# A change to a kernel

A Trainium2 kernel in raw Bass. Each change is traced through the code before it is run; then its result is given, and at the end why.

## The inputs

From the reference program:

~~~python
D_MODEL = 2048
BATCH = 1
SEQ = 256
DEPTH = 1
CONV_WIDTH = D_MODEL // 2
CONV_K = 3
HEAD_DIM = 128
ATTN_WIDTH = D_MODEL // 2
N_HEADS = ATTN_WIDTH // HEAD_DIM
D_FF = 4 * D_MODEL
BLOCK_Q = 128
EPS = 1e-6
SPLIT_SIZES = (CONV_WIDTH, CONV_WIDTH, CONV_WIDTH,
               ATTN_WIDTH, ATTN_WIDTH, ATTN_WIDTH,
               N_HEADS, D_MODEL, D_MODEL)
IN_COLS = sum(SPLIT_SIZES)
SPLIT_POINTS = tuple(int(v) for v in np.cumsum(SPLIT_SIZES)[:-1])
MIX_WIDTH = D_MODEL
ATTN_WIDTH_2 = MIX_WIDTH // 2
ATTN_HEADS = ATTN_WIDTH_2 // HEAD_DIM
POOL_WIDTH = MIX_WIDTH - ATTN_WIDTH_2
POOL_WINDOWS = (2, 4, 8, 16)
POOL_GROUPS = len(POOL_WINDOWS)
POOL_GROUP_WIDTH = POOL_WIDTH // POOL_GROUPS
IN_WIDTH = 3 * ATTN_WIDTH_2 + POOL_WIDTH
MOBA_BLOCK = 256
MOBA_TOPK = 3
Q_CHUNK = 64
REL_BUCKETS = 32
REL_MAX_DIST = 1024
D_FF_2 = 256 * ((8 * D_MODEL // 3 + 255) // 256)
CONV_WIDTH_2 = 3
NEG = -1e30
_drawn_inputs = setup_inputs
def setup_inputs(seed=0):
    out = dict(first_inputs(seed))
    for name, value in second_inputs(seed + 1).items():
        if name != "x":
            out[name + "_2"] = value
    return out
def setup_inputs(seed=0):
    import zlib
    import numpy as np
    out = dict(_drawn_inputs(seed))
    spreads = {}
    factors = {'b_gate': 8.0,
     'g_mlp': 3.001,
     'attn_norm_g_2': 4.535,
     'q_norm_g_2': 8.0,
     'k_norm_g_2': 8.0,
     'ffn_norm_g_2': 4.358,
     'conv_b_2': 8.0}
    for name, (base, spread) in spreads.items():
        noise = np.random.default_rng([zlib.crc32(name.encode()), seed]).standard_normal(out[name].shape)
        drawn = base * np.exp(spread * noise) if base else spread * noise
        out[name] = __import__('jax').numpy.asarray(drawn.astype(out[name].dtype))
    for name, factor in factors.items():
        out[name] = (out[name] * factor).astype(out[name].dtype)
    return out
~~~

## The kernel

This version passes the check below. Parts that the changes do not touch are left out, as marked.

~~~python
import concourse.bass as bass
from concourse import mybir
from contextlib import ExitStack
P = 128
T = 256
D = 2048
NKC = D // P
CW = 1024
FF2 = 5632
FT = FF2 // P
EPS = 1e-6
SCALE = 128.0 ** -0.5
NR = 5
NS = 5
AHEAD = NS - 1
UNIT = 1024
C_ID, C_J, C_TRI, C_ONE, C_M, C_IC = 0, 128, 256, 384, 512, 768
C_N = 832
class Queue:
    def __init__(self, sem):
        self.sem, self.n, self.prog, self.seen = sem, 0, [], {}
    def wait(self, deps):
        for d in deps:
            if d is None:
                continue
            if isinstance(d, list):
                self.wait(d)
                continue
            sem, value = d
            if self.seen.get(id(sem), 0) < value:
                self.seen[id(sem)] = value
                self.prog.append(("wait", sem, value))
    def do(self, method, *args, after=(), inc=True, chain=False, **kw):
        self.wait(after)
        if chain:
            self.wait([self.now])
        self.prog.append(("op", method, args, kw, (self.sem, 1) if inc else None))
        if inc:
            self.n += 1
        return self.now
    def dma(self, method, out, in_, sem, after=(), **kw):
        self.wait(after)
        self.prog.append(("op", method, (out, in_), kw, (sem, 16)))
    def step(self, method, *args, after=(), **kw):
        return self.do(method, *args, after=after, chain=True, **kw)
    @property
    def now(self):
        return (self.sem, self.n)
    def play(self, eng):
        for step in self.prog:
            if step[0] == "wait":
                eng.wait_ge(step[1], step[2])
            else:
                ins = step[1](*step[2], **step[3])
                if step[4]:
                    ins.then_inc(*step[4])
def build(nc, io):
    f32, f32r = mybir.dt.float32, mybir.dt.float32r
    ALU, AF, AX = mybir.AluOpType, mybir.ActivationFunctionType, mybir.AxisListType.X
    add, sub, mul, mx = ALU.add, ALU.subtract, ALU.mult, ALU.max
    ctx = ExitStack()
    with ctx:
        def sb(name, shape, dt=f32, c=ctx):
            return c.enter_context(nc.sbuf_tensor(name, shape, dt))
        def sem(name):
            return ctx.enter_context(nc.semaphore(name))
        RAW = sb("RAW", [P, NR, UNIT])
        WH = sb("WH", [P, NS, UNIT], f32r)
        WL = sb("WL", [P, NS, UNIT], f32r)
        XT = sb("XT", [P, 2, D])
        XHL = sb("XHL", [P, NKC, 2 * T], f32r)
        TA = sb("TA", [P, 4, T])
        TB = sb("TB", [P, 4, 272])
        TC = sb("TC", [P, 4, 272])
        PB = sb("PB", [P, 4, 384])
        PT = sb("PT", [P, 4, 384])
        VEC = sb("VEC", [P, 512])
        CONST = sb("CONST", [P, C_N])
        RB = sb("RB", [P, T])
        SM = sb("SM", [P, 128])
        NC = sb("NC", [P, 64])
        DG = sb("DG", [P, 2, P])
        SQ = sb("SQ", [P, 512])
        with ExitStack() as c:
            Q1 = sb("Q1", [P, 8, T], c=c)
            K1 = sb("K1", [P, 8, T], c=c)
            V1 = sb("V1", [P, 2, 1024], c=c)
            SEL = sb("SEL", [40, 8, P], f32r, c=c)
            CR = sb("CR", [40, T], f32r, c=c)
            LF2 = sb("LF2", [P, 2, 40], c=c)
            FTR = sb("FTR", [16, T], c=c)
        with ExitStack() as c:
            sb("QKpad", [P, 4096], c=c)
            OH = sb("OH", [32, 512], c=c)
            RELT = sb("RELT", [32, 8], c=c)
            ER = sb("ER", [8, 384], c=c)
            VR = sb("VR", [P, 4, P], c=c)
        with ExitStack() as c:
            sb("SQpad", [P, 2048], c=c)
            SQA = sb("SQA", [P, 4, T], c=c)
            SQB = sb("SQB", [P, 4, T], c=c)
        MHL = sb("MHL", [P, NKC, 2 * T], f32r)
        with ExitStack() as c:
            sb("QK2pad", [P, 4096], c=c)
            GF = sb("GF", [P, D], c=c)
        with ExitStack() as c:
            Q2 = sb("Q2", [P, 8, T], c=c)
            K2 = sb("K2", [P, 8, T], c=c)
            V2 = sb("V2", [P, 2, 1024], c=c)
            BIAS = sb("BIAS", [P, 8, T], c=c)
        AHL = sb("AHL", [P, 8, 2 * T], f32r)
        CHL = sb("CHL", [P, 8, 2 * T], f32r)
        PS = ctx.enter_context(nc.psum_tensor("PS", [P, 8, 512], f32))
        ERD = nc.dram_tensor("er_scratch", [8, 384], f32).ap()
        ID = CONST[:, C_ID:C_ID + P]
        ONE = CONST[:, C_ONE:C_ONE + P]
        M = CONST[:, C_M:C_M + T]
        s_raw = [sem(f"s_raw{i}") for i in range(NR)]
        s_x = [sem(f"s_x{i}") for i in range(5)]
        s_id, s_gm = sem("s_id"), sem("s_gm")
        s_vr = sem("s_vr")
        s_const = sem("s_const")
        s_rel = sem("s_rel")
        s_er = sem("s_er")
        s_wp = sem("s_wp")
        s_gf = sem("s_gf")
        s_out = [sem("s_out0"), sem("s_out1")]
        PE = Queue(sem("s_pe"))
        V = Queue(sem("s_dve"))
        A = Queue(sem("s_act"))
        SP = Queue(None)
        mm, tt, ts = nc.tensor.matmul, nc.vector.tensor_tensor, nc.vector.tensor_scalar
        stt = nc.vector.scalar_tensor_tensor
        act = nc.scalar.activation
        def over4(ap, n=4):
            return ap[:, None, :].to_broadcast([P, n, ap.shape[-1]])
        units = []
        w1 = io["w_in"][0]
        w2 = io["w_in_2"][0]
        made = {}
        def stream(w, row0, kcs, col0, ncols, per):
            key = (w.tensor.name, w.offset, row0, tuple(kcs), col0, ncols)
            if key not in made:
                made[key] = []
                for i in range(0, len(kcs), per):
                    r = row0 + kcs[i] * P
                    src = w[r:r + per * P, col0:col0 + ncols].rearrange("(k p) n -> p k n", p=P)
                    units.append((src, per, ncols))
                    made[key].append((len(units) - 1, kcs[i:i + per]))
            return made[key]
        def weight_order():
            k16, k8 = list(range(NKC)), list(range(8))
            def put(w, ks, col, row0=0):
                stream(w, row0, ks, col, 512, 2)
# ... lines 155 to 166 left out
            for g in range(4):
                put(io["w_mix_out"][0], k16, 512 * g)
            for seg in range(4):
                for g in range(4):
                    put(io["w_ff1"][0], k16, 2048 * seg + 512 * g)
                for g in range(4):
                    put(io["w_ff2"][0], k16, 512 * g, 2048 * seg)
            for c in (0, 1024, 512, 1536, 3072, 3584):
                put(w2, k16, c)
# ... lines 176 to 182 left out
            for what, si, g in FFN2:
                if what == "gate":
                    put(io["w_up_2"][0], k16, 512 * g)
                elif what == "val":
                    put(io["w_up_2"][0], k16, FF2 + 512 * g)
                else:
                    g0, g1 = SEGS[si]
                    put(io["w_down_2"][0], list(range(4 * (g1 - g0))), 512 * g, 512 * g0)
# ... lines 191 to 193 left out
        SEGS = ((0, 3), (3, 7), (7, 11))
# ... lines 195 to 203 left out
        WO_ORDER = [8, 9, 10, 11, 0, 1, 2, 3, 12, 13, 14, 15, 4, 5, 6, 7]
        POOL_AT = (8, 14)
# ... lines 206 to 208 left out
        def wview(buf, u):
            _, per, n = units[u]
            return buf[:, u % (NR if buf is RAW else NS), 0:per * n].rearrange("p (k n) -> p k n", k=per)
        def paired(u):
            return WH[:, u % NS, 0:NKC * 16].rearrange("p (k n) -> p k n", k=NKC)
        def load_to(u):
            while state["load"] <= min(u, len(units) - 1):
                i = state["load"]
                SP.dma(nc.sync.dma_start, wview(RAW, i), units[i][0], s_raw[i % NR], after=[raw_free.get(i - NR)])
                state["load"] += 1
        def split_to(u):
# ... lines 220 to 231 left out
        free = [[], []]
# ... lines 233 to 235 left out
        tk = {}
        def later(gen):
            pending.append(gen)
        def pump():
            if pending:
                try:
                    next(pending[0])
                except StopIteration:
                    pending.pop(0)
                    evac_done[0] = V.now
        def flush():
            while pending:
                pump()
        def need(key, d=None):
            d = tk if d is None else d
            while key not in d:
                assert pending, key
                pump()
            return d[key]
        def side():
            s = turn[0]
            while free[s] is None:
                assert pending
                pump()
            PE.wait([free[s]])
            free[s] = None
            return s, 4 * s
        def take():
            s, b = side()
            turn[0] ^= 1
            return s, b
        def feature_item(parts, src, tok, mid=(), small=False):
            s, b = side() if small else take()
            mid = dict(mid)
            for n, (u, kcs, banks, first, last) in enumerate(parts):
                split_to(u)
                PE.wait([split_done[u]])
                h, l = wview(WH, u), wview(WL, u)
                for k, kc in enumerate(kcs):
                    PE.wait([need(kc, tok)])
                    for j, bank in enumerate(banks):
                        st = first and k == 0
                        en = last and k == len(kcs) - 1
                        PE.do(mm, PS[:, b + bank, :], h[:, k, j * P:(j + 1) * P], src[:, kc, :],
                              start=st, stop=False, inc=False)
                        end = j == len(banks) - 1 and k == len(kcs) - 1
                        t = PE.do(mm, PS[:, b + bank, 0:T], l[:, k, j * P:(j + 1) * P], src[:, kc, 0:T],
                                  start=False, stop=en, inc=end)
                hl_free[u] = t
                split_to(u + AHEAD)
                pump()
                pump()
                if n in mid:
                    for fn in mid[n]:
                        fn()
            if not small:
                flush()
            return s, b, t
        def f_item():
            (u, kcs), = stream(w1, 0, ALLK, C0["f"], 8, 16)
            s, b = take()
            split_to(u)
            PE.wait([split_done[u]])
            for kc in kcs:
                t = PE.do(mm, PS[0:16, b, :], paired(u)[:, kc, :], XHL[:, kc, :], start=kc == 0, stop=kc == NKC - 1,
                          inc=kc == NKC - 1)
            hl_free[u] = t
            split_to(u + AHEAD)
            def rest():
                tk["ft"] = V.step(nc.vector.tensor_reduce, FTR[:], PS[0:16, b, :].rearrange("p (h t) -> p t h", h=2),
                                  AX, add, after=[t])
                free[s] = [tk["ft"]]
                yield
            later(rest())
        def wide(w, row0, kcs, col0):
            st = stream(w, row0, kcs, col0, 512, 2)
            return [(u, k, range(4), i == 0, i == len(st) - 1) for i, (u, k) in enumerate(st)]
        def token_item(units_, src, tok, n, mid=(), at=None):
            s, b = at or take()
            mid = dict(mid)
            total = sum(len(k) for _, k in units_)
            seen = 0
            for i, (u, kcs) in enumerate(units_):
                split_to(u)
                PE.wait([split_done[u]])
                h, l = wview(WH, u), wview(WL, u)
                for k, kc in enumerate(kcs):
                    PE.wait([need(kc, tok)])
                    seen += 1
                    for tb in range(2):
                        xh = src[:, kc, tb * P:(tb + 1) * P]
                        xl = src[:, kc, T + tb * P:T + (tb + 1) * P]
                        o = PS[:, b + tb, 0:n]
                        PE.do(mm, o, xh, h[:, k, :], start=seen == 1, stop=False, inc=False)
                        PE.do(mm, o, xh, l[:, k, :], start=False, stop=False, inc=False)
                        t = PE.do(mm, o, xl, h[:, k, :], start=False, stop=seen == total,
                                  inc=tb == 1 and k == len(kcs) - 1)
                hl_free[u] = t
                split_to(u + AHEAD)
                pump()
                pump()
                if i in mid:
                    for fn in mid[i]:
                        fn()
            flush()
            return s, b, t
        def fold(s, b, t):
            a = A.step(nc.scalar.copy, TA[:], PS[:, b:b + 4, T:2 * T], after=[t, evac_done[0]])
            v = V.step(tt, TA[:], TA[:], PS[:, b:b + 4, 0:T], add, after=[a])
            free[s] = [v]
            return v
        def fold_scaled(it, r, rt):
            v = fold(*it)
            yield
            v = V.step(tt, TA[:], TA[:], over4(r), mul, after=[v, rt])
            yield
            return v
        def split4(dst, c0, after, tok):
            a = A.step(act, dst[:, c0:c0 + 4, 0:T], TA[:], AF.Copy, after=after)
            v = V.step(tt, dst[:, c0:c0 + 4, T:2 * T], TA[:], dst[:, c0:c0 + 4, 0:T].bitcast(f32), sub, after=[a])
            for c in range(4):
                tok[c0 + c] = v
        def split_gain(dst, c, src, col, after):
            a = A.do(act, dst[:, c, 0:T], src, AF.Copy, scale=VEC[:, col:col + 1], after=after)
            return V.do(stt, dst[:, c, T:2 * T], src, VEC[:, col:col + 1], dst[:, c, 0:T].bitcast(f32), mul, sub,
                        after=[a])
        def rsqrt(dst, ms, tmp, t):
            a = A.step(act, dst, ms, AF.Ln, after=[t])
            a = A.step(act, dst, dst, AF.Exp, scale=-0.5, after=[a])
            v = V.step(tt, tmp, dst, dst, mul, after=[a])
            yield
            v = V.step(tt, tmp, tmp, ms, mul, after=[v])
            v = V.step(ts, tmp, tmp, -0.5, 1.5, mul, add, after=[v])
            yield
            return V.step(tt, dst, dst, tmp, mul, after=[v])
        SUM1, SUM2 = NC[:, 0:8], NC[:, 8:16]
        MS, MS2, TMP = NC[:, 16:18], NC[:, 18:20], NC[:, 20:22]
        R = {n: NC[:, 24 + 2 * i:26 + 2 * i] for i, n in enumerate(("r1", "r2", "rf", "r3", "r4"))}
        def squares(sums, g, n, t):
            for tb in range(2):
                a = A.step(act, SQ[:, 0:n], XT[:, tb, n * g:n * g + n], AF.Square,
                           accum_out=sums[:, 4 * tb + g:4 * tb + g + 1], after=[t])
            return a
        def mean_square(dst, sums, t, eps, k=4):
            v = V.step(nc.vector.tensor_reduce, dst, sums.rearrange("p (b g) -> p b g", b=2)[:, :, 0:k], AX, add,
                       after=[t])
            return V.step(ts, dst, dst, 1.0 / D, eps, mul, add, after=[v])
        def diagonal(key, t):
            for tb in range(2):
                v = V.step(ts, DG[:, tb, :], ID, R[key][:, tb:tb + 1], None, mul, after=[t, spread_read[0]])
            return v
        def norm_columns(key, skey, k=4):
            t = need(skey)
            def rest():
                v = mean_square(MS, SUM1, t, EPS, k)
                v = yield from rsqrt(R[key], MS, TMP, v)
                tk[key, "column"] = v
                tk[key, "diagonal"] = diagonal(key, v)
                yield
            later(rest())
        spread_read = [None]
        def spread_item(key):
            t = need((key, "diagonal"))
            s, b = side()
            PE.wait([t])
            for tb in range(2):
                e = PE.do(mm, PS[:, b, tb * P:(tb + 1) * P], ONE, DG[:, tb, :], start=True, stop=True, inc=tb == 1)
            spread_read[0] = e
            def rest():
                tk[key] = V.step(nc.vector.tensor_copy, RB[:], PS[:, b, 0:T], after=[e])
                free[s] = [tk[key]]
                yield
            later(rest())
        def split_bank(dst, c, ps, col, after, tok):
            a = [A.do(act, dst[:, c + i, 0:T], ps[:, T * i:T * i + T], AF.Copy, scale=VEC[:, col + i:col + i + 1],
                      after=after) for i in range(2)][-1]
            for i in range(2):
                tok[c + i] = V.do(stt, dst[:, c + i, T:2 * T], ps[:, T * i:T * i + T], VEC[:, col + i:col + i + 1],
                                  dst[:, c + i, 0:T].bitcast(f32), mul, sub, after=[a])
            return tok[c + 1]
        def turn_x_item(g, gain, tok):
            t = need(("x", g))
            s, b = side()
            PE.wait([t])
            for i in range(4):
                for tb in range(2):
                    o = (i % 2) * T + tb * P
                    e = PE.do(nc.tensor.transpose, PS[:, b + i // 2, o:o + P],
                              XT[:, tb, 512 * g + P * i:512 * g + P * i + P], ID, inc=i == 3 and tb == 1)
            def rest():
                for n in range(2):
                    c = 4 * g + 2 * n
                    v = split_bank(XHL, c, PS[:, b + n, :], gain + c, [e], tok)
                    yield
                free[s] = [v]
                tk["turned", g] = v
            later(rest())
        def v_evac(it, key, dst, col0, rc, extra=None):
            s, b, t = it
            for tb in range(2):
                a = A.do(act, dst[:, tb, col0:col0 + 512], PS[:, b + tb, :], AF.Copy, scale=R[rc][:, tb:tb + 1],
                         after=[t, tk[rc, "column"], extra])
            free[s] = [a]
            tk[key] = a
            yield
        def proj_evac(it, key, dst, c0, rkey, scale=1.0, extra=None):
            v = fold(*it)
            yield
            tk[key] = V.step(stt, dst[:, c0:c0 + 4, :], TA[:], scale, over4(RB[:]), mul, mul,
                             after=[v, tk[rkey], extra])
            yield
# ... lines 447 to 465 left out
        def turn_item(key, pkey):
            pt = need(pkey)
            s, b = side()
            PE.wait([pt])
            for h in range(4):
                for dst, src in ((0, 256), (128, 0), (256, 128)):
                    e = PE.do(nc.tensor.transpose, PS[:, b + h, dst:dst + P], PB[:, h, src:src + P], ID,
                              inc=h == 3 and dst == 256)
            pb_free[0] = e
            def rest():
                a = A.step(nc.scalar.copy, PT[:], PS[:, b:b + 4, 0:384], after=[e, pt_free[0]])
                free[s] = [a]
                tk[key] = a
                yield
            later(rest())
        def pv_item(h0, vv, dst, keys, tok):
            after = [need(k) for k in keys]
            s, b = side()
            PE.wait([after])
            for h in range(4):
                c = (h0 + h) * P
                PE.do(mm, PS[:, b + h, 0:T], vv[:, 0, c:c + P], PT[:, h, 0:T], start=True, stop=False, inc=False)
                e = PE.do(mm, PS[:, b + h, P:T], vv[:, 1, c:c + P], PT[:, h, T:384], start=False, stop=True,
                          inc=h == 3)
            pt_free[0] = e
            def rest():
                a = A.step(act, dst[:, h0:h0 + 4, 0:T], PS[:, b:b + 4, 0:T], AF.Copy, after=[e])
                v = V.step(tt, dst[:, h0:h0 + 4, T:2 * T], PS[:, b:b + 4, 0:T],
                           dst[:, h0:h0 + 4, 0:T].bitcast(f32), sub, after=[a])
                free[s] = [v]
                for h in range(4):
                    tok[h0 + h] = v
                yield
            later(rest())
        def residual_evac(it, g, key=None, scaled=None):
            s, b, t = it
            x4 = XT[:, :, 512 * g:512 * g + 512]
            if scaled:
                for tb in range(2):
                    v = V.step(stt, XT[:, tb, 512 * g:512 * g + 512], XT[:, tb, 512 * g:512 * g + 512],
                               R[scaled][:, tb:tb + 1], PS[:, b + tb, :], mul, add,
                               after=[t, tk[scaled, "column"]])
            else:
                v = V.step(tt, x4, x4, PS[:, b:b + 2, :], add, after=[t])
            free[s] = [v]
            tk["x", g] = v
            yield
# ... lines 513 to 516 left out
        xd = io["x"][0].rearrange("(t p) n -> p t n", p=P)
        A.dma(nc.scalar.dma_start, CONST[:, 0:P], io["const"][:, 0:P], s_id)
        A.dma(nc.scalar.dma_start, VR[0:16, 0, :], io["g_mix"].rearrange("a (r c) -> (a r) c", c=P), s_gm)
        x_piece = [0, 1, 2, 2, 3, 3, 4, 4]
        for i, (c0, c1) in enumerate(((0, 256), (256, 512), (512, 1024), (1024, 1536), (1536, 2048))):
            SP.dma(nc.sync.dma_start, XT[:, :, c0:c1], xd[:, :, c0:c1], s_x[i])
        load_to(NR - 1)
        SP.dma(nc.sync.dma_start, CONST[:, P:C_N], io["const"][:, P:C_N], s_const)
        def table(name):
            A.prog.append(("op", nc.scalar.preload_act_table_set, (name,), {}, None))
        LN_EXP, LN, SIG = "natural_log_exp_and_others", "natural_log", "sigmoid_and_others"
        G_MIX, G_MLP, G_FIN, G_AT2, G_FF2, B_GATE, P_SC, Q_G, K_G = 0, 16, 32, 48, 64, 80, 112, 120, 121
        CONV1, CB2 = 128, 152
        def cw2(j, t):
            n = j * 88 + t
            return 256 + n if n < 256 else 240 + n - 256
        def rows(ap):
            return ap.rearrange("a (r c) -> (a r) c", c=P)
        c2 = rows(io["conv_w_2"][0])
        loads = [(16, rows(io["g_mlp"])), (32, io["g_final"].rearrange("(r c) -> r c", c=P)),
# ... lines 537 to 540 left out
        for at, src in loads:
            r = at % P
            SP.dma(nc.sync.dma_start, VR[r:r + src.shape[0], at // P, :], src, s_vr)
        vr_t = (s_vr, 16 * len(loads))
        table(LN_EXP)
        SP.dma(nc.sync.dma_start, SM[:, 64:72], io["b_f"].to_broadcast([P, 8]), s_rel)
        SP.dma(nc.sync.dma_start, RELT[:], io["rel_bias_2"].rearrange("h b -> b h"), s_rel,
              allow_slow_non_contiguous=True)
        SP.dma(nc.sync.dma_start, OH[:], io["onehot"], s_rel)
        rel_t = (s_rel, 48)
        def vec_item():
            s, b = side()
            PE.wait([(s_const, 16), vr_t])
            for g, n in enumerate((122, 120, 128, 128)):
                t = PE.do(nc.tensor.transpose, PS[:, b, g * P:g * P + n], VR[0:n, g, :], ID[0:n, 0:n], inc=g == 3)
            V.step(nc.vector.tensor_copy, VEC[:, 16:122], PS[:, b, 16:122], after=[t])
            V.step(nc.vector.tensor_copy, VEC[:, 128:248], PS[:, b, 128:248])
            v = V.step(nc.vector.tensor_copy, VEC[:, 256:512], PS[:, b, 256:512])
            free[s] = [v]
        ALLK = list(range(NKC))
        K8 = list(range(8))
        xtok = {}
        pend = []
        PE.wait([(s_id, 16)])
        for u in range(8):
            if u == 1:
                PE.wait([(s_gm, 16)])
                t = PE.do(nc.tensor.transpose, PS[:, 7, 0:16], VR[0:16, 0, :], ID[0:16, 0:16])
                gm_t = V.do(nc.vector.tensor_copy, VEC[:, 0:16], PS[:, 7, 0:16], after=[t])
            PE.wait([(s_x[x_piece[u]], 16), gm_t if u == 7 else None])
            for c in range(2):
                for tb in range(2):
                    e = PE.do(nc.tensor.transpose, PS[:, u, c * T + tb * P:c * T + (tb + 1) * P],
                              XT[:, tb, (2 * u + c) * P:(2 * u + c + 1) * P], ID, inc=c == 1 and tb == 1)
            pend.append(e)
        first = wide(w1, 0, ALLK, C0["q"])
        for u in range(8):
            v = split_bank(XHL, 2 * u, PS[:, u, :], G_MIX + 2 * u, [pend[u], gm_t], xtok)
            free[u // 4] = [v]
            if u < NS:
                split_to(u)
        def first_squares():
            for g in range(4):
                tk["sum", 0] = squares(SUM1, g, 512, (s_x[4], 16))
                yield
            tk["sum"] = tk["sum", 0]
        later(first_squares())
        def w1_item(name, half=0, mid=()):
            return feature_item(wide(w1, 0, ALLK, C0[name] + 512 * half), XHL, xtok, mid)
        def rel_item():
            s, b = side()
            PE.wait([rel_t])
            e = PE.do(mm, PS[0:8, b, 0:384], RELT[:], OH[:, 0:384], start=True, stop=True)
            v = V.step(nc.vector.tensor_copy, ER[:], PS[0:8, b, 0:384], after=[e])
            free[s] = [v]
            A.dma(nc.scalar.dma_start, ERD, ER[:], s_er, after=[v])
        er_t = (s_er, 16)
        it = feature_item(first, XHL, xtok, {4: [lambda: norm_columns("r1", "sum")], 7: [lambda: spread_item("r1")]})
        later(proj_evac(it, "q0", Q1, 0, "r1", SCALE))
        it = w1_item("k", 0, {2: [vec_item], 3: [rel_item]})
        later(proj_evac(it, "k0", K1, 0, "r1"))
        V.step(tt, SEL[:], ID[0:40, 0:8, None].to_broadcast([40, 8, P]), ID[0:40, 32:40, None].to_broadcast([40, 8, P]),
               add, after=[(s_id, 16)])
        V.step(tt, SM[0:16, 88:96], ID[0:16, 0:8], ID[0:16, 8:16], add)
        lf_zero = V.step(nc.vector.memset, LF2[:], 0.0)
        f_item()
        Z, AB, MN = SM[:, 40:56], SM[:, 72:88], SM[:, 24:40]
        def log_f_item():
            t = need("ft")
            s, b = side()
            PE.wait([t, lf_zero])
            for tb in range(2):
                e = PE.do(mm, PS[:, b, 8 * tb:8 * tb + 8], FTR[:, tb * P:(tb + 1) * P], SM[0:16, 88:96],
                          start=True, stop=True, inc=tb == 1)
            def rest():
                for tb in range(2):
                    v = V.step(stt, Z[:, 8 * tb:8 * tb + 8], PS[:, b, 8 * tb:8 * tb + 8], R["r1"][:, tb:tb + 1],
                               SM[:, 64:72], mul, add, after=[e, tk["r1", "column"], rel_t])
                free[s] = [v]
                v = V.step(ts, AB, Z, -1.0, None, mul, after=[v])
                v = V.step(tt, AB, AB, Z, mx, after=[v])
                a = A.step(act, AB, AB, AF.Exp, scale=-1.0, after=[v])
                table(LN)
                a = A.step(act, AB, AB, AF.Ln, bias=ONE[:, 0:1], after=[a, (s_const, 16)])
                table(LN_EXP)
                v = V.step(ts, MN, Z, 0.0, None, ALU.min, after=[v])
                yield
                for c in (0, 32):
                    tk["lf"] = V.step(tt, LF2[:, :, c:c + 8], MN.rearrange("p (a h) -> p a h", a=2),
                                      AB.rearrange("p (a h) -> p a h", a=2), sub, after=[v, a])
                yield
            later(rest())
        TRI = CONST[:, C_TRI:C_TRI + P]
        TRI1 = CONST[:, C_TRI:C_TRI + 2 * P]
        def running_item():
            t = need("lf")
            s, b = side()
            PE.wait([t])
            PE.do(mm, PS[:, b, 0:8], TRI, LF2[:, 0, 0:8], start=True, stop=True, inc=False)
            PE.do(mm, PS[:, b, 8:16], ONE, LF2[:, 0, 0:8], start=True, stop=False, inc=False)
            PE.do(mm, PS[:, b, 8:16], TRI, LF2[:, 1, 0:8], start=False, stop=True, inc=False)
            PE.do(mm, PS[0:40, b + 1, 0:T], LF2[:, 0, :], TRI1, start=True, stop=False, inc=False)
            e = PE.do(mm, PS[0:40, b + 1, P:T], LF2[:, 1, :], TRI, start=False, stop=True)
            def rest():
                tk["cq"] = V.step(nc.vector.tensor_copy, SM[:, 40:56], PS[:, b, 0:16], after=[e])
                a = A.step(act, CR[:], PS[0:40, b + 1, 0:T], AF.Copy, scale=-1.0, after=[e])
                tk["cr"] = V.step(stt, CR[32:40, :], PS[32:40, b + 1, 0:T], -1.0, CR[32:40, :].bitcast(f32), mul, sub,
                                  after=[a])
                free[s] = [tk["cr"]]
                yield
            later(rest())
        it = token_item(stream(w1, 0, ALLK, C0["v"], 512, 2), XHL, xtok, 512, {3: [log_f_item], 6: [running_item]})
        later(v_evac(it, "v0", V1, 0, "r1", er_t))
        def taps(src, dst, t, cols, bias):
            for i in range(4):
                w = [VEC[:, c:c + 1] for c in cols[i]]
                if bias is None:
                    a = A.do(act, dst[:, i, :], src[:, i, 2:258], AF.Copy, scale=w[2], after=[t])
                else:
                    a = A.do(act, dst[:, i, :], src[:, i, 2:258], AF.Identity, scale=w[2],
                             bias=VEC[:, bias[i]:bias[i] + 1], after=[t])
            yield
            out = []
            for i in range(4):
                out.append(V.do(stt, dst[:, i, :], src[:, i, 1:257], VEC[:, cols[i][1]:cols[i][1] + 1], dst[:, i, :],
                                mul, add, after=[a]))
            yield
            for i in range(4):
                v = V.do(stt, dst[:, i, :], src[:, i, 0:256], VEC[:, cols[i][0]:cols[i][0] + 1], dst[:, i, :],
                         mul, add, after=[out[i]])
            yield
            return v
        def cc_evac(it):
            v = fold(*it)
            yield
            V.step(tt, TB[:, :, 0:T], TA[:], over4(RB[:]), mul, after=[v])
            yield
        def cv_evac(it, g):
            v = yield from fold_scaled(it, RB[:], tk["r1"])
            v = V.step(tt, TC[:, :, 2:258], TA[:], TB[:, :, 0:T], mul, after=[v])
            yield
            tk["y", g] = yield from taps(TC, TB[:, :, 0:T], v,
                                         [[CONV1 + 8 * j + 4 * g + i for j in range(3)] for i in range(4)], None)
        def cb_evac(it, g):
            v = yield from fold_scaled(it, RB[:], tk["r1"])
            v = V.step(tt, TA[:], TA[:], TB[:, :, 0:T], mul, after=[v, tk["y", g]])
            yield
            split4(CHL, 4 * g, [v], ctok)
        def qk1_item(h0, keys, pkey):
            after = [need(k) for k in keys]
            s, b = side()
            PE.wait([after])
            for h in range(4):
                H = h0 + h
                bk = b + h
                PE.do(mm, PS[:, bk, 0:T], Q1[:, H, P:T], K1[:, H, :], start=True, stop=False, inc=False)
                PE.do(mm, PS[:, bk, 0:T], SEL[:, H, :], CR[:], start=False, stop=True, inc=False)
                PE.do(mm, PS[:, bk, T:384], Q1[:, H, 0:P], K1[:, H, 0:P], start=True, stop=False, inc=False)
                e = PE.do(mm, PS[:, bk, T:384], SEL[:, H, :], CR[:, 0:P], start=False, stop=True, inc=h == 3)
            def rest():
                for h in range(4):
                    H = h0 + h
                    V.do(stt, PB[:, h, 0:T], PS[:, b + h, 0:T], SM[:, 48 + H:49 + H], M, add, add,
                         after=[e, tk["cq"], pb_free[0], V.now])
                    v = V.do(stt, PB[:, h, T:384], PS[:, b + h, T:384], SM[:, 40 + H:41 + H], M[:, P:T], add, add)
                free[s] = [v]
                yield
                yield from softmax(pkey, v)
            later(rest())
        V.step(nc.vector.memset, TC[:, :, 0:2], 0.0)
        atok, ctok, mtok = {}, {}, {}
        def attention1(half, n):
            h0 = 4 * half
            q, k, p, pt, v = (f"{x}{half}" for x in ("q", "k", "p", "pt", "v"))
            return ({n: [lambda: qk1_item(h0, [q, k, "cr", "cq"], p)]}, {6: [lambda: turn_item(pt, p)]},
                    {4: [lambda: pv_item(h0, V1, AHL, [pt, v], atok)]})
        m = attention1(0, 6)
        it = w1_item("cc", 0, m[0])
        later(cc_evac(it))
        it = w1_item("cv", 0, m[1])
        later(cv_evac(it, 0))
        it = w1_item("cb", 0, m[2])
        later(cb_evac(it, 0))
        it = w1_item("q", 1)
        later(proj_evac(it, "q1", Q1, 4, "r1", SCALE))
        it = w1_item("k", 1)
        later(proj_evac(it, "k1", K1, 4, "r1"))
        it = token_item(stream(w1, 0, ALLK, C0["v"] + 512, 512, 2), XHL, xtok, 512)
        later(v_evac(it, "v1", V1, 512, "r1"))
# ... lines 730 to 736 left out
        def gate_evac(it, g, half, dst):
            v = yield from fold_scaled(it, RB[:], tk["r1"])
            for i in range(4):
                c = B_GATE + 16 * half + 4 * g + i
                tk["gate", half] = A.do(act, dst[:, i, 0:T], TA[:, i, :], AF.Sigmoid, bias=VEC[:, c:c + 1], after=[v])
            yield
        def conv_evac(it):
            v = fold(*it)
            yield
            V.step(tt, TB[:, :, 0:T], TB[:, :, 0:T], TA[:], mul, after=[v, tk["gate", 0]])
            yield
        def attn_evac(it, g):
            v = fold(*it)
            yield
            v = V.step(tt, TA[:], TA[:], TC[:, :, 0:T], mul, after=[v, tk["gate", 1]])
            yield
            v = V.step(tt, TA[:], TA[:], TB[:, :, 0:T], add, after=[v])
            yield
            split4(MHL, 4 * g, [v], mtok)
# ... lines 756 to 764 left out
            it = feature_item(wide(io["w_attn_out"][0], 0, K8, 512 * g), AHL, atok)
            later(attn_evac(it, g))
        table(LN_EXP)
        branches_t = it[2]
        xtok = {}
        for g in range(4):
            mid = {3: [lambda: turn_x_item(g - 1, G_MLP, xtok)]} if g else {}
            it = token_item(stream(io["w_mix_out"][0], 0, ALLK, 512 * g, 512, 2), MHL, mtok, 512, mid)
            later(residual_evac(it, g, "sum"))
        def ff_evac(it, g, r, tok):
            v = yield from fold_scaled(it, RB[:], tk[r])
            v = V.step(stt, TA[:], TA[:], 0.0, TA[:], mx, mul, after=[v])
            yield
            split4(MHL, 4 * g, [v], tok)
        def final_evac(it, g):
            s, b, t = it
            x4 = XT[:, :, 512 * g:512 * g + 512]
            v = V.step(tt, x4, x4, PS[:, b:b + 2, :], add, after=[t])
            free[s] = [v]
            yield
            a = squares(SUM1, g, 512, v)
            yield
            v = V.step(tt, x4, x4, GF[:, None, 512 * g:512 * g + 512].to_broadcast([P, 2, 512]), mul,
                       after=[a, (s_gf, 16)])
            tk["x", g] = v
            yield
            tk["sum"] = squares(SUM2, g, 512, v)
            if g == 3:
                tk["both sums"] = tk["sum"]
            yield
        def bias_item():
            s, b = side()
            PE.wait([(s_wp, 16)])
            for h in range(8):
                e = PE.do(mm, PS[:, b + h // 2, (h % 2) * T:(h % 2 + 1) * T], CONST[:, C_J:C_J + P], K2[:, h, :],
                          start=True, stop=True, inc=h == 7)
            def rest():
                tk["bias"] = V.step(tt, BIAS[:], PS[:, b:b + 4, :].rearrange("p a (h t) -> p (a h) t", h=2),
                                    over4(M, 8), add, after=[e])
                free[s] = [tk["bias"]]
                yield
            later(rest())
        nxt = {}
        for seg in range(4):
            utok = {}
            for g in range(4):
                if seg == 1 and g == 0:
                    SP.dma(nc.sync.dma_start, K2[:], bass.AP(ERD.tensor, ERD.offset, [[1, P], [384, 8], [1, T]]), s_wp,
                           after=[er_t, branches_t])
                    SP.dma(nc.sync.dma_start, GF[:], io["g_final"].rearrange("(a n) -> a n", a=1).to_broadcast([P, D]),
                           s_gf)
                mid = {2: [lambda: turn_x_item(3, G_MLP, xtok)], 4: [lambda: norm_columns("r2", "sum")],
                       6: [lambda: spread_item("r2")]} if seg == 0 and g == 0 else {}
                it = feature_item(wide(io["w_ff1"][0], 0, ALLK, 2048 * seg + 512 * g), XHL, xtok, mid)
                later(ff_evac(it, g, "r2", utok))
            for g in range(4):
                mid = {5: [bias_item]} if seg == 1 and g == 0 else {}
                if seg == 3 and g:
                    mid = {5: [lambda: turn_x_item(g - 1, G_AT2, nxt)]}
                it = token_item(stream(io["w_ff2"][0], 2048 * seg, ALLK, 512 * g, 512, 2), MHL, utok, 512, mid)
                later(final_evac(it, g) if seg == 3 else residual_evac(it, g))
        xtok = nxt
        def w2_item(col, mid=()):
            return feature_item(wide(w2, 0, ALLK, col), XHL, xtok, mid)
        TQ = TB[:].rearrange("p a b -> p (a b)")[:, 0:1024].rearrange("p (a b) -> p a b", a=4)
        eps_t = V.step(nc.vector.memset, SM[:, 2:3], EPS)
        def norm2_columns():
            t = need("both sums")
            def rest():
                v = mean_square(MS, SUM1, t, EPS)
                v2 = mean_square(MS2, SUM2, t, 0.0)
                tk["rf", "column"] = v = yield from rsqrt(R["rf"], MS, TMP, v)
                v = V.step(tt, MS2, MS2, R["rf"], mul, after=[v, v2])
                v = V.step(tt, MS2, MS2, R["rf"], mul, after=[v])
                v = V.step(ts, MS2, MS2, EPS, None, add, after=[v])
                yield
                v = yield from rsqrt(R["r3"], MS2, TMP, v)
                v = V.step(tt, R["r3"], R["r3"], R["rf"], mul, after=[v])
                tk["r3", "column"] = v
                tk["r3", "diagonal"] = diagonal("r3", v)
                yield
            later(rest())
        def qk_evac(it, key, dst, c0, sq, extra=None):
            yield from proj_evac(it, key, dst, c0, "r3", extra=extra)
            tk[key, "sq"] = A.step(act, sq[:], dst[:, c0:c0 + 4, :], AF.Square, after=[tk[key], extra])
            yield
        def head_norm(key, sq, dst, c0, gcol):
            t = need((key, "sq"))
            s, b = side()
            PE.wait([t])
            for h in range(4):
                e = PE.do(mm, PS[:, b + h // 2, (h % 2) * T:(h % 2 + 1) * T], ONE, sq[:, h, :], start=True, stop=True,
                          inc=h == 3)
            tk[key, "free"] = e
            def rest():
                ps = PS[:, b:b + 2, :]
                r, tmp = (x[:].rearrange("p (a h) t -> p a (h t)", a=2) for x in (TA, TQ))
                a = A.step(act, r, ps, AF.Ln, scale=1.0 / P, bias=SM[:, 2:3], after=[e, evac_done[0], eps_t])
                a = A.step(act, r, r, AF.Exp, scale=-0.5, after=[a])
                a = A.step(act, tmp, r, AF.Square, after=[a])
                yield
                v = V.step(stt, tmp, ps, P * EPS, tmp, add, mul, after=[a])
                free[s] = [v]
                v = V.step(ts, tmp, tmp, -0.5 / P, 1.5, mul, add, after=[v])
                yield
                v = V.step(tt, TA[:], TA[:], TQ[:], mul, after=[v])
                yield
                tk[key, "n"] = V.step(stt, dst[:, c0:c0 + 4, :], dst[:, c0:c0 + 4, :], VEC[:, gcol:gcol + 1], TA[:],
                                      mul, mul, after=[v])
                yield
            later(rest())
        def qk2_item(h0, keys, pkey):
            after = [need(k) for k in keys]
            s, b = side()
            PE.wait([after])
            for h in range(4):
                H = h0 + h
                PE.do(mm, PS[:, b + h, 0:T], Q2[:, H, P:T], K2[:, H, :], start=True, stop=True, inc=False)
                e = PE.do(mm, PS[:, b + h, T:384], Q2[:, H, 0:P], K2[:, H, 0:P], start=True, stop=True, inc=h == 3)
            def rest():
                V.step(stt, PB[:, :, 0:T], PS[:, b:b + 4, 0:T], SCALE, BIAS[:, h0:h0 + 4, :], mul, add,
                       after=[e, tk["bias"], pb_free[0]])
                v = V.do(stt, PB[:, :, T:384], PS[:, b:b + 4, T:384], SCALE, BIAS[:, h0:h0 + 4, P:T], mul, add)
                free[s] = [v]
                yield
                yield from softmax(pkey, v)
            later(rest())
        def pool_evac(it, i):
            v = fold(*it)
            yield
            v = V.step(tt, TC[:, :, 16:272], TA[:], over4(RB[:]), mul, after=[v, tk["r3"]])
            A.step(nc.scalar.copy, TA[:], TC[:, :, 16:272], after=[v])
            copied = A.now
            V.do(nc.vector.memset, TB[:, :, 0:16], 0.0)
            V.do(nc.vector.memset, TC[:, :, 0:16], 0.0)
            v = V.step(tt, TB[:, :, 16:272], TC[:, :, 16:272], TC[:, :, 15:271], add, after=[v])
            yield
            if i == 0:
                v = V.step(tt, TC[:, 2:4, 16:272], TB[:, 2:4, 16:272], TB[:, 2:4, 14:270], add, after=[v, copied])
                sums = ((0, TB, 2), (2, TC, 4))
            else:
                v = V.step(tt, TC[:, :, 16:272], TB[:, :, 16:272], TB[:, :, 14:270], add, after=[v, copied])
                yield
                v = V.step(tt, TB[:, :, 16:272], TC[:, :, 16:272], TC[:, :, 12:268], add, after=[v])
                yield
                v = V.step(tt, TC[:, 2:4, 16:272], TB[:, 2:4, 16:272], TB[:, 2:4, 8:264], add, after=[v])
                sums = ((0, TB, 8), (2, TC, 16))
            yield
            for j, buf, w in sums:
                k = {2: 0, 4: 1, 8: 2, 16: 3}[w]
                ic = CONST[:, C_IC + 16 * k:C_IC + 16 * k + 16]
                o = TA[:, j:j + 2, :]
                x1 = V.step(tt, buf[:, j:j + 2, 16:32], buf[:, j:j + 2, 16:32], over4(ic, 2), mul, after=[v])
                V.step(stt, o[:, :, 16:T], buf[:, j:j + 2, 32:272], 1.0 / w, o[:, :, 16:T], mul, sub,
                       after=[v, copied])
                x2 = V.step(tt, o[:, :, 0:16], buf[:, j:j + 2, 16:32], o[:, :, 0:16], sub, after=[x1])
                yield
            split4(MHL, 8 + 4 * i, [x2], ptok)
        def pool_parts(i):
            parts = []
            for g in (2 * i, 2 * i + 1):
                (u, _), = stream(io["pool_w_2"][0][g], 0, [0, 1], 0, 256, 2)
                n = g % 2
                parts.append((u, [8 + 2 * g, 9 + 2 * g], [2 * n, 2 * n + 1], True, True))
            return parts
        def pooled(it, i):
            v = fold(*it)
            yield
            for j in range(4):
                t = split_gain(MHL, 8 + 4 * i + j, TA[:, j, :], P_SC + 4 * i + j, [v])
                mtok[8 + 4 * i + j] = t
            yield
        def qk_norm(key, sq, dst, c0, gcol):
            return lambda: head_norm(key, sq, dst, c0, gcol)
# ... lines 939 to 951 left out
        def pool_item(i):
            later(pooled(feature_item(pool_parts(i), MHL, ptok, small=True), i))
        def v2_item(i, mid):
            col = 2048 + 512 * i
            at = POOL_AT[i]
            return token_item(stream(w2, 0, ALLK[:at], col, 512, 2) + stream(w2, 0, ALLK[at:], col, 512, 2), XHL,
                              xtok, 512, {**mid, at // 2 - 1: [lambda: pool_item(i)]})
# ... lines 959 to 971 left out
        def up_taps(it, tile0, dst):
            v = fold(*it)
            yield
            v = V.step(tt, TC[:, :, 2:258], TA[:], over4(RB[:]), mul, after=[v, tk["r4"]])
            yield
            return (yield from taps(TC, dst, v, [[cw2(j, tile0 + i) for j in range(3)] for i in range(4)],
                                    [CB2 + tile0 + i for i in range(4)]))
        def gate2_evac(it, g):
            if g == 0:
                V.step(nc.vector.memset, TC[:, :, 0:2], 0.0)
            v = yield from up_taps(it, 4 * g, TB[:, :, 0:T])
            a = A.step(act, TA[:], TB[:, :, 0:T], AF.Sigmoid, after=[v])
            tk["silu"] = V.step(tt, TB[:, :, 0:T], TB[:, :, 0:T], TA[:], mul, after=[a])
            yield
        def val2_evac(it, g, c0, tok):
            v = yield from up_taps(it, FT + 4 * g, TA[:])
            v = V.step(tt, TA[:], TA[:], TB[:, :, 0:T], mul, after=[v, tk["silu"]])
            yield
            split4(MHL, c0, [v], tok)
        def out_evac(it, g):
            s, b, t = it
            for tb, (q, eng) in enumerate(((A, nc.scalar), (SP, nc.sync))):
                o = XT[:, tb, 512 * g:512 * g + 512]
                v = V.step(tt, o, o, PS[:, b + tb, :], add, after=[t])
                q.dma(eng.dma_start, io["out"][0][tb * P:(tb + 1) * P, 512 * g:512 * g + 512], o, s_out[tb], after=[v])
            free[s] = [v]
            yield
# ... lines 999 to 1016 left out
        assert len(units) == n_units == state["split"]
        SP.wait([(s_out[0], 64), (s_out[1], 64), er_t])
        block = ctx.enter_context(nc.Block())
        @block.sync
        def _(eng):
            SP.play(eng)
        @block.scalar
        def _(eng):
            A.play(eng)
        @block.vector
        def _(eng):
            V.play(eng)
        @block.tensor
        def _(eng):
            PE.play(eng)
_INS = ["x", "g_mix", "w_in", "b_f", "b_gate", "conv_w", "w_conv_out", "w_attn_out", "w_mix_out", "g_mlp", "w_ff1",
# ... lines 1033 to 1054 left out
def kernel(**inputs):
# ... lines 1056 to 1063 left out
    for n, a in src.items():
        arrays[f"in_{n}"] = a
        io[n] = nc.dram_tensor(f"in_{n}", a.shape, _mybir.dt.from_np(a.dtype), kind="ExternalInput").ap()
    io["out"] = nc.dram_tensor("out_y", (1, T, D), _mybir.dt.float32, kind="ExternalOutput").ap()
# ... lines 1068 to 1071 left out
~~~

## The check

Each version is built for the chip and then run in the instruction-level simulator with its race detector on. The run must end, and the outputs must be finite and agree with the reference within bounds. A version can fail by a data race, a semaphore race, a deadlock, NaN or inf, wrong values, a read of memory that it has not written, or a refusal by the build. The simulator fills memory that was never written with NaN and refuses most reads of bytes that still belong to an earlier tile.

## Change 1, to the kernel above

~~~diff
--- before.py
+++ after.py
@@ -86,7 +86,7 @@
             K1 = sb("K1", [P, 8, T], c=c)
             V1 = sb("V1", [P, 2, 1024], c=c)
             SEL = sb("SEL", [40, 8, P], f32r, c=c)
-            CR = sb("CR", [40, T], f32r, c=c)
+            CR = sb("CR", [40, 384], f32r, c=c)
             LF2 = sb("LF2", [P, 2, 40], c=c)
             FTR = sb("FTR", [16, T], c=c)
         with ExitStack() as c:
@@ -111,7 +111,7 @@
         AHL = sb("AHL", [P, 8, 2 * T], f32r)
         CHL = sb("CHL", [P, 8, 2 * T], f32r)
         PS = ctx.enter_context(nc.psum_tensor("PS", [P, 8, 512], f32))
-        ERD = nc.dram_tensor("er_scratch", [8, 384], f32).ap()
+        ERD = nc.dram_tensor("er_scratch", [P, 8, 384], f32).ap()
         ID = CONST[:, C_ID:C_ID + P]
         ONE = CONST[:, C_ONE:C_ONE + P]
         M = CONST[:, C_M:C_M + T]
@@ -593,7 +593,7 @@
             e = PE.do(mm, PS[0:8, b, 0:384], RELT[:], OH[:, 0:384], start=True, stop=True)
             v = V.step(nc.vector.tensor_copy, ER[:], PS[0:8, b, 0:384], after=[e])
             free[s] = [v]
-            A.dma(nc.scalar.dma_start, ERD, ER[:], s_er, after=[v])
+            A.dma(nc.scalar.dma_start, ERD.rearrange("p h n -> h p n"), ER[:, None, :].to_broadcast([8, P, 384]), s_er, after=[v])
         er_t = (s_er, 16)
         it = feature_item(first, XHL, xtok, {4: [lambda: norm_columns("r1", "sum")], 7: [lambda: spread_item("r1")]})
         later(proj_evac(it, "q0", Q1, 0, "r1", SCALE))
@@ -643,9 +643,12 @@
             e = PE.do(mm, PS[0:40, b + 1, P:T], LF2[:, 1, :], TRI, start=False, stop=True)
             def rest():
                 tk["cq"] = V.step(nc.vector.tensor_copy, SM[:, 40:56], PS[:, b, 0:16], after=[e])
-                a = A.step(act, CR[:], PS[0:40, b + 1, 0:T], AF.Copy, scale=-1.0, after=[e])
-                tk["cr"] = V.step(stt, CR[32:40, :], PS[32:40, b + 1, 0:T], -1.0, CR[32:40, :].bitcast(f32), mul, sub,
-                                  after=[a])
+                both = ((0, T), (T, P))
+                for c, n in both:
+                    a = A.do(act, CR[:, c:c + n], PS[0:40, b + 1, 0:n], AF.Copy, scale=-1.0, after=[e])
+                for c, n in both:
+                    tk["cr"] = V.do(stt, CR[32:40, c:c + n], PS[32:40, b + 1, 0:n], -1.0,
+                                    CR[32:40, c:c + n].bitcast(f32), mul, sub, after=[a])
                 free[s] = [tk["cr"]]
                 yield
             later(rest())
@@ -691,12 +694,11 @@
             s, b = side()
             PE.wait([after])
             for h in range(4):
+                PE.do(mm, PS[:, b + h, 0:384], SEL[:, h0 + h, :], CR[:], start=True, stop=False, inc=False)
+            for h in range(4):
                 H = h0 + h
-                bk = b + h
-                PE.do(mm, PS[:, bk, 0:T], Q1[:, H, P:T], K1[:, H, :], start=True, stop=False, inc=False)
-                PE.do(mm, PS[:, bk, 0:T], SEL[:, H, :], CR[:], start=False, stop=True, inc=False)
-                PE.do(mm, PS[:, bk, T:384], Q1[:, H, 0:P], K1[:, H, 0:P], start=True, stop=False, inc=False)
-                e = PE.do(mm, PS[:, bk, T:384], SEL[:, H, :], CR[:, 0:P], start=False, stop=True, inc=h == 3)
+                PE.do(mm, PS[:, b + h, 0:T], Q1[:, H, P:T], K1[:, H, :], start=False, stop=False, inc=False)
+                e = PE.do(mm, PS[:, b + h, T:384], Q1[:, H, 0:P], K1[:, H, 0:P], start=False, stop=True, inc=h == 3)
             def rest():
                 for h in range(4):
                     H = h0 + h
@@ -792,25 +794,13 @@
             if g == 3:
                 tk["both sums"] = tk["sum"]
             yield
-        def bias_item():
-            s, b = side()
-            PE.wait([(s_wp, 16)])
-            for h in range(8):
-                e = PE.do(mm, PS[:, b + h // 2, (h % 2) * T:(h % 2 + 1) * T], CONST[:, C_J:C_J + P], K2[:, h, :],
-                          start=True, stop=True, inc=h == 7)
-            def rest():
-                tk["bias"] = V.step(tt, BIAS[:], PS[:, b:b + 4, :].rearrange("p a (h t) -> p (a h) t", h=2),
-                                    over4(M, 8), add, after=[e])
-                free[s] = [tk["bias"]]
-                yield
-            later(rest())
         nxt = {}
         for seg in range(4):
             utok = {}
             for g in range(4):
                 if seg == 1 and g == 0:
-                    SP.dma(nc.sync.dma_start, K2[:], bass.AP(ERD.tensor, ERD.offset, [[1, P], [384, 8], [1, T]]), s_wp,
-                           after=[er_t, branches_t])
+                    SP.dma(nc.sync.dma_start, BIAS[:], bass.AP(ERD.tensor, ERD.offset + P - 1, [[8 * 384 - 1, P], [384, 8], [1, T]]),
+                           s_wp, after=[er_t, branches_t])
                     SP.dma(nc.sync.dma_start, GF[:], io["g_final"].rearrange("(a n) -> a n", a=1).to_broadcast([P, D]),
                            s_gf)
                 mid = {2: [lambda: turn_x_item(3, G_MLP, xtok)], 4: [lambda: norm_columns("r2", "sum")],
@@ -818,7 +808,9 @@
                 it = feature_item(wide(io["w_ff1"][0], 0, ALLK, 2048 * seg + 512 * g), XHL, xtok, mid)
                 later(ff_evac(it, g, "r2", utok))
             for g in range(4):
-                mid = {5: [bias_item]} if seg == 1 and g == 0 else {}
+                if seg == 2 and g == 0:
+                    tk["bias"] = V.step(tt, BIAS[:], BIAS[:], over4(M, 8), add, after=[(s_wp, 16)])
+                mid = {}
                 if seg == 3 and g:
                     mid = {5: [lambda: turn_x_item(g - 1, G_AT2, nxt)]}
                 it = token_item(stream(io["w_ff2"][0], 2048 * seg, ALLK, 512 * g, 512, 2), MHL, utok, 512, mid)
~~~

### Trace

1. Hunks in diff order.
- `CR` grows from [40, 256] to [40, 384] f32r; `LF2` and `FTR` follow it in the same block.
- `ERD` becomes [128, 8, 384].
- `rel_item`: the DMA writes 128 copies of `ER` into `ERD`; semaphore `s_er`.
- `running_item`: two ACT copies and two DVE `stt` fill `CR[:, 0:256]` and `CR[:, 256:384]` from bank b+1; `step` becomes `do`.
- `qk1_item`: one 384-column `SEL`×`CR` matmul opens each bank; the Q·K matmuls accumulate after it.
- `bias_item` is removed.
- At seg 1, g 0 the DMA writes `BIAS` instead of `K2`, with a new pattern; semaphore `s_wp`.
- `BIAS += M` is issued on DVE at seg 2, g 0.

2. SBUF layout, in bytes per partition from the common base B of the four sibling blocks. The Bass context frees a tensor on exit, so the blocks overlay each other.
- Block 1: `Q1` 0–8192, `K1` 8192–16384, `V1` 16384–24576, `SEL` 24576–28672, `CR` 28672–30208 (was 29696), `LF2` 30208–30528, `FTR` 30528–31552.
- Block 2: pad to 16384, `OH` 16384–18432, `RELT` to 18464, `ER` to 20000, `VR` to 22048.
- `MHL` is allocated after those blocks close and spans 0–32768. Block 1 at 31552 still lies inside it, so the total does not grow.
- After `MHL`, from C = B+32768: `Q2` 0–8192, `K2` 8192–16384, `V2` 16384–24576, `BIAS` 24576–32768. `GF` is at 16384–24576, on `V2` and not on `BIAS`.
- `AHL` and `CHL` are allocated after that block closes: `AHL` 0–16384, `CHL` 16384–32768. `BIAS` therefore overlays `CHL[:, 4:8]`, where `K2` overlaid `AHL[:, 4:8]`.

3. Does the wider `CR` touch a live tensor? Its new bytes 29696–30208 were `LF2` and the start of `FTR`, and both move up. Block 2 ends at 22048 and block 3 at 16384. The first `MHL` write is `split4(MHL, 4 * g, [v], mtok)` in `attn_evac`, behind PE items issued after the attention matmuls. No live tensor shares those bytes.

4. The `ERD` write. The destination `h p n` has steps [384, 8], [3072, 128], [1, 384], so each element is named once. The source is [row, 8], [0, 128], [1, 384], with partitions from dim 0. The Trainium skill, DMA: Bandwidth & Descriptors, allows a repeated source and forbids only a repeated destination. That makes 1024 runs of 1536 bytes over 8 engines, 128 each, far below 65,535. `after=[v]` orders the read behind the copy into `ER`. `ER` (18464–20000) lies under `V1`, and `v_evac(it, "v0", V1, 0, "r1", er_t)` still waits for `s_er` ≥ 16. One DMA raises `s_er`, by 16.

5. The `BIAS` pattern. The address is 127 + 3071p + 384h + t = 3072p + 384h + (127 − p + t), which is copy p, head h, column 127 − p + t.
- p=0: columns 127..382. p=64: 63..318. p=127: 0..255. All lie within 0..383.
- The largest address is 127 + 390017 + 2688 + 255 = 393087, below 128·8·384 = 393216.
- The old path loaded `K2[p,h,t] = ER[h, p+t]` and multiplied by `CONST[:, C_J:C_J + P]`. A reversal matrix gives `ER[h, 127−i+t]`, the same value.
- The contents of `C_J` are built in lines left out. A bias that depends on t − i needs exactly this reversal, so the printed indices agree.

6. Does the `BIAS` DMA overwrite `CHL[:, 4:8]` too early? It waits on `branches_t = it[2]`, the last matmul of the last `w_attn_out` item. `CHL` is read by PE only as a matmul source. The conv-out items sit in the left-out lines 756–764, before the `w_attn_out` item of the same loop, and `attn_evac` adds the `TB` they produce. The Trainium skill, PSUM — Partial Sum Buffer, states that matmuls start and complete in program order, so `branches_t` covers those reads. The `split4(CHL, ...)` writes precede them through `PE.wait([need(kc, tok)])`. The later `GF` DMA, issued on SP behind that same wait, lands on `CHL[:, 0:4]`, bytes disjoint from `BIAS`.

7. `BIAS += M`. `V.step` waits for `(s_wp, 16)` and for `V.now`. Only one printed DMA raises `s_wp`, so 16 means the data has landed. `M` is covered because `vec_item` has `PE.wait([(s_const, 16), vr_t])` and DVE waits on its result t. `over4(M, 8)` is [128, 8, 256], an SBUF input starting at partition 0 like `BIAS`. The reader in `qk2_item` has `after=[e, tk["bias"], pb_free[0]]`, and the key is set at seg 2, well before it is read. The DMA was issued in seg 1 with both of its waits long met, so DVE cannot block on a cycle.

8. Waits removed with `bias_item`.
- `PE.wait([(s_wp, 16)])` guarded the read of `K2`; nothing now DMAs into `K2`.
- Later writes of `K2`/`Q2` over `AHL` come from DVE through `fold`, behind PE matmuls later than `branches_t`.
- `side()` did not flip `turn`, so bank alternation is unchanged, and `free[s]` keeps the previous user's token for the next `take()`.

9. `running_item`, ACT side. The trips are (c, n) = (0, 256) and (256, 128), both with `after=[e]`. They write disjoint columns, and both read bank b+1 from one engine. The chain wait is gone, so what did it order? The earlier ACT instruction is a weight-split copy into `WH`, and `CR` has no earlier writer. At the same time DVE copies `PS[:, b, 0:16]`, a different bank.

10. `running_item`, DVE side. Both `stt` wait on `a`, the token of the second copy. The Trainium skill, PSUM — Partial Sum Buffer, gives the ScalarE queue as strict FIFO, and the count only reaches that value once both copies have incremented it. DVE's reads of bank b+1 thus follow both ACT reads, so no bank collision arises. The two `stt` touch columns 0:256 and 256:384, with one PSUM input each, at partitions 32:40. `tk["cr"]` is the last DVE count, so it also covers the `cq` copy and the first `stt`. `free[s]` and `need("cr")` both use it. All 384 columns of `CR` are written before PE reads them.

11. `qk1_item` accumulation for bank b+h, h = 0..3.
- `SEL[:, h0+h, :]` is [40, 128] and `CR[:]` is [40, 384], both f32r. The output is 384 ≤ 512 columns in one bank.
- `start=True` clears that bank's bits and sets columns 0:384 on all four quadrants.
- The other three starts hit other banks.
- Then `0:T` adds Q[128:256]·K and `T:384` adds Q[0:128]·K[0:128], both onto set bits.
- `CR[:, 256:384]` equals the old `CR[:, 0:P]`, high and low rows alike, so the sums match the old ones up to order of addition.
- `stop=True` falls only on the `T:384` matmul of each bank, which is the last one issued there, so each bank's group is closed before `e`.
- `e` increments on h=3, and the evacuation waits on it.

12. Weighing. No certain fault appears: the indices stay in bounds, every new read has a writer and a wait, and the accumulation bits hold. The riskiest new access is the DMA into `BIAS` over `CHL[:, 4:8]`, closed by `after=[er_t, branches_t]`. Lesser risks are the zero-step SBUF source of the `ERD` DMA and the unchained ACT and DVE pairs on `CR`. The forecast is a pass.

Verdict before the run: it passes the check (chance of passing: 80 in 100).

### Result

The version passed the check. It also gave the right result on a Trainium2 chip.

## Why change 1 passed

A near version failed with a data race:

~~~text
PsumBankConflict: PSUM bank conflict (core 0): DVE READ(PS) and the earlier Activation READ(PS) both use PSUM bank 1, partitions 32-63, and nothing orders them: the earlier instruction is Activation instruction #64 and engine DVE is only synchronized with Activation instructions through #63.
Prior Instruction I-1924 : ACT Activation out=[dt.float32r@CR_set+256:[[384, 40], [1, 128]]] in=[dt.float32@PS_set+512:[[4096, 40], [1, 128]], 0, -1, 0] func=ActivationFunctionType.Copy  update:S[s_act]++1
[cut]
~~~

From that version to this one:

~~~diff
--- before.py
+++ after.py
@@ -644,6 +644,8 @@
             def rest():
                 tk["cq"] = V.step(nc.vector.tensor_copy, SM[:, 40:56], PS[:, b, 0:16], after=[e])
-                for c, n in ((0, T), (T, P)):
+                both = ((0, T), (T, P))
+                for c, n in both:
                     a = A.do(act, CR[:, c:c + n], PS[0:40, b + 1, 0:n], AF.Copy, scale=-1.0, after=[e])
+                for c, n in both:
                     tk["cr"] = V.do(stt, CR[32:40, c:c + n], PS[32:40, b + 1, 0:n], -1.0,
                                     CR[32:40, c:c + n].bitcast(f32), mul, sub, after=[a])
@@ -696,5 +698,5 @@
             for h in range(4):
                 H = h0 + h
-                PE.do(mm, PS[:, b + h, 0:T], Q1[:, H, P:T], K1[:, H, :], start=False, stop=True, inc=False)
+                PE.do(mm, PS[:, b + h, 0:T], Q1[:, H, P:T], K1[:, H, :], start=False, stop=False, inc=False)
                 e = PE.do(mm, PS[:, b + h, T:384], Q1[:, H, 0:P], K1[:, H, 0:P], start=False, stop=True, inc=h == 3)
             def rest():
~~~

The tightest spot is the evacuation of bank `b + 1` in `running_item`, where two ScalarE copies and two VectorE `stt` read one PSUM bank.

The Trainium skill, PSUM — Partial Sum Buffer, states the rule: ScalarE and VectorE on the same bank and 32-partition quadrant at once collide, read against read included. The message applies the same rule.

Here the second `for c, n in both:` keeps it right. Both copies are issued first, so `a` is the token of the second copy when either `stt` takes `after=[a]`.

In the near version one loop, `for c, n in ((0, T), (T, P)):`, interleaved them. The first `stt` waited only for the first copy, #63, while the second copy was unordered against it. The message names that second copy: I-1924, Activation #64, writing `CR_set+256` over 128 columns. Its source `PS_set+512` is 512 fp32 in, so bank 1, and b = 0. The DVE instruction is cut from the message; it is likely the first `stt`, whose `PS[32:40, b + 1, 0:n]` lies in partitions 32-63. The original kernel had a single copy, which `after=[a]` covered. The near version on the chip: not run.

The trace in hindsight. Step 2 miscounts: the printed code has three sibling blocks on base B, not four, and two more on C. Step 10 decided it: both `stt` wait on the second copy's token, the order the near version lacked. Recounted: `CR` 28672 + 1536 = 30208, `FTR` ends at 31552, largest `ERD` address 393087 below 393216, 128 runs per engine. Step 5 inferred the contents of `C_J`, which left-out lines build, and step 6 placed the conv-out items, the readers of `CHL`, in left-out lines. Step 2 assumed that sibling blocks overlay. The passing check and the right result on the chip settle the reversal and the zero-step source of the `ERD` DMA; the quiet race detector supports the `BIAS` overlay being ordered by `branches_t`.

To carry over. When one ScalarE evacuation of a PSUM bank is split into several instructions and VectorE reads the same bank and quadrant, check that each ScalarE read is ordered against each VectorE read, for instance by making the first VectorE read wait on the last ScalarE read, not just on the one whose output it consumes.
